# A change to a kernel

A Trainium2 kernel in Tile for eight cores. Each change is traced through the code before it is run; then its result is given, and at the end why.

## The inputs

From the reference program:

~~~python
D_MODEL = 1024
BATCH = 1
SEQ = 1024
DEPTH = 2
N_META = 16
ATT_HEAD_DIM = 64
ATT_HEADS = D_MODEL // ATT_HEAD_DIM
ATT_KV_HEADS = ATT_HEADS // 8
ATT_WIDTH = ATT_HEADS * ATT_HEAD_DIM
ATT_KV_WIDTH = ATT_KV_HEADS * ATT_HEAD_DIM
WINDOW = 128
ATT_BLOCK = 128
ROT_DIM = ATT_HEAD_DIM // 4
ROPE_THETA = 500000.0
M_HEADS = 4
M_V_DIM = D_MODEL // M_HEADS
M_QK_DIM = M_V_DIM // 2
M_WIDTH = M_HEADS * M_V_DIM
M_QK_WIDTH = M_HEADS * M_QK_DIM
CHUNK = 64
CONV_K = 4
MIX_WIDTH = ATT_WIDTH + M_WIDTH
SPLIT_SIZES = (ATT_WIDTH, ATT_KV_WIDTH, ATT_KV_WIDTH, ATT_WIDTH,
               M_QK_WIDTH, M_QK_WIDTH, M_WIDTH, M_HEADS, M_HEADS, M_WIDTH, M_WIDTH)
IN_WIDTH = sum(SPLIT_SIZES)
EPS = 1e-6
NEG = -1e30
kernel_name = "hymba_swa_sink_mlstm_hybrid"
_drawn_inputs = setup_float32
def setup_float32(seed: int = 0) -> dict:
    key = jax.random.key(0)
    ks = jax.random.split(key, 13)
    f32 = jnp.float32
    n = lambda k, shape, s: jax.random.normal(k, shape, f32) * s
    return {
        "x": n(ks[0], (BATCH, SEQ, D_MODEL), 1.0),
        "meta": n(ks[1], (N_META, D_MODEL), 1.0),
        "norm_g": 1.0 + n(ks[2], (DEPTH, D_MODEL), 0.02),
        "w_in": n(ks[3], (DEPTH, D_MODEL, IN_WIDTH), D_MODEL ** -0.5),
        "attn_q_norm_g": 1.0 + n(ks[4], (DEPTH, ATT_HEAD_DIM), 0.02),
        "attn_k_norm_g": 1.0 + n(ks[5], (DEPTH, ATT_HEAD_DIM), 0.02),
        "attn_sink": n(ks[6], (DEPTH, ATT_HEADS), 0.5),
        "mlstm_conv_w": n(ks[7], (DEPTH, CONV_K, 2 * M_QK_WIDTH), CONV_K ** -0.5),
        "mlstm_conv_b": n(ks[8], (DEPTH, 2 * M_QK_WIDTH), 0.02),
        "mlstm_b_i": n(ks[9], (DEPTH, M_HEADS), 0.1),
        "mlstm_b_f": jnp.linspace(3.0, 6.0, M_HEADS, dtype=f32)[None, :] + n(ks[10], (DEPTH, M_HEADS), 0.1),
        "mlstm_out_norm_g": 1.0 + n(ks[11], (DEPTH, M_WIDTH), 0.02),
        "w_out": n(ks[12], (DEPTH, MIX_WIDTH, D_MODEL), 0.5 * MIX_WIDTH ** -0.5),
    }
def setup_float32(seed=0):
    import zlib
    import numpy as np
    out = dict(_drawn_inputs(seed))
    spreads = {}
    factors = {'norm_g': 8.0,
     'attn_q_norm_g': 8.0,
     'attn_k_norm_g': 8.0,
     'attn_sink': 8.0,
     'mlstm_conv_b': 48.505,
     'mlstm_b_i': 64.0,
     'mlstm_out_norm_g': 8.0}
    for name, (base, spread) in spreads.items():
        noise = np.random.default_rng([zlib.crc32(name.encode()), seed]).standard_normal(out[name].shape)
        drawn = base * np.exp(spread * noise) if base else spread * noise
        out[name] = __import__('jax').numpy.asarray(drawn.astype(out[name].dtype))
    for name, factor in factors.items():
        out[name] = (out[name] * factor).astype(out[name].dtype)
    return out
def setup_inputs():
    return {k: jnp.asarray(v).astype(jnp.bfloat16) for k, v in setup_float32(0).items()}
~~~

## The kernel

This version passes the check below. Parts that the changes do not touch are left out, as marked.

~~~python
import math
from contextlib import nullcontext
import numpy as np
from concourse import mybir
import concourse.bass as bass
F = mybir.dt.float32
H = mybir.dt.float16
B = mybir.dt.bfloat16
U = mybir.dt.uint16
A = mybir.ActivationFunctionType
O = mybir.AluOpType
X = mybir.AxisListType.X
# ... lines 13 to 17 left out
NT = 9
# ... lines 19 to 21 left out
GROUPS = ((0, 1, 2, 3, 4), (5, 6, 7, 8))
def input_shard_spec():
    return {}
def _consts():
    t = np.arange(128)
    prev = np.where(t[None, :] > t[:, None], 0.0, -1e30)
    own = np.where(t[None, :] <= t[:, None], 0.0, -1e30)
    mk = np.zeros((128, 2, WD), np.float32)
    mk[:, 0, 0:128], mk[:, 0, 128:256] = prev, own
    mk[:, 1, 16:144], mk[:, 1, 144:272] = prev, own
    mk0 = np.full((128, 2, WD), -1e30, np.float32)
    mk0[:, 0, 257:273] = own[:, 0:16]
    mk0[:, 1, 0:16] = own[:, 0:16]
    maskT = np.where(t[:, None] <= t[None, :], 1e30, -1e30).astype(np.float32)
    pos = np.arange(1040, dtype=np.float32)
    inv = (500000.0 ** (-np.arange(0, 16, 2, dtype=np.float32) / 16)).astype(np.float32)
    ang = (pos[:, None] * inv[None, :]).astype(np.float32)
    c, s = np.cos(ang), np.sin(ang)
    rope = np.concatenate([c, c, -s, s], 1).astype(np.float32)
    rt = np.zeros((128, NT, 32), np.float32)
    rt[:16, 0] = rope[:16]
    for j in range(8):
        rt[:, j + 1] = rope[16 + 128 * j:16 + 128 * (j + 1)]
    oneh = np.zeros((8, 8), np.float32)
# ... lines 46 to 48 left out
    return mk, mk0, maskT, rt, oneh
def kernel(tc, ins, outs):
# ... lines 51 to 53 left out
    V, S, G, PE = nc.vector, nc.scalar, nc.gpsimd, nc.tensor
    D = nc.sync
# ... lines 56 to 59 left out
    mk_np, mk0_np, maskT_np, rt_np, oneh_np = _consts()
    def const(a, name, dt=None):
        return nc.inline_tensor(a.astype(dt) if dt else a, name=name)
    bf = ml_dtypes.bfloat16
    with tc.sbuf_pool(name="cst", bufs=1) as cp, tc.sbuf_pool(name="wk", bufs=2) as wp, \
            tc.psum_pool(name="ps", bufs=1) as pp:
        def ct(shape, dt, name):
            return cp.tile(shape, dt, name=name)
        def pa(shape, dt, name):
            return pp.tile(shape, dt, name=name, tag="A", bufs=3)
        def pb(shape, dt, name):
            return pp.tile(shape, dt, name=name, tag="B", bufs=3)
        NR = 56
        rows = ct([NR, 128], B, "rows")
        Ibf = ct([128, 128], B, "Ibf")
        xm = ct([16, 1024], B, "xm")
        xn = ct([128, 8 * (GA + GB)], U, "xn")
# ... lines 77 to 83 stand in the diff
        cb = ins["mlstm_conv_b"][:, :].rearrange("l (s c) -> l s c", s=2)
        for s in range(2):
            D.dma_start(rows[16 + 8 * s:24 + 8 * s, :], cw[:, s, bass.ds(hp * 128, 128)])
        D.dma_start(rows[32:36, :], cb[:, :, bass.ds(hp * 128, 128)].rearrange("l s c -> (l s) c"))
# ... lines 88 to 101 stand in the diff
        def load_w(l, part):
            wv = ins["w_in"][l].rearrange("(k p) c -> p k c", p=128)
            for (o, n, d) in ((pid * 128, 128, 0), (1024 + kvh * 64, 64, 128), (1152 + kvh * 64, 64, 192),
# ... lines 105 to 111 stand in the diff
        def load_wo(l):
            wv = ins["w_out"][l].rearrange("(k p) c -> p k c", p=128)
# ... lines 114 to 138 stand in the diff
        load_wo(0)
        load_if(1)
        load_w(1, slice(0, 9))
        load_wo(1)
        I16 = ct([128, 128], H, "I16")
        I32 = ct([128, 128], F, "I32")
        ones = ct([128, 272], H, "ones")
        oneb = ct([128, 1], B, "oneb")
        onef = ct([128, 128], F, "onef")
        neg = ct([128, 128], B, "neg")
        zf = ct([128, 128], F, "zf")
        nhalf = ct([128, 8], F, "nhalf")
        shI = ct([16, 128], H, "shI")
        shJ = ct([16, 128], H, "shJ")
        hT = ct([128, 4, 272], F, "hT")
        htok = ct([128, 2, 512], F, "htok")
        xT = ct([128, 8, 8, 128], B, "xT")
        xmT = ct([128, 8, 16], B, "xmT")
        Wlo = ct([128, 8, 192], H, "Wlo")
        W0h = W[0][:].bitcast(H)
# ... lines 159 to 162 left out
        kT = ct([128, 2, 1152], H, "kT")
        va = ct([128, NT, 64], H, "va")
        vm = ct([128, 128], H, "vm")
# ... lines 166 to 171 left out
        gsb = ct([128, 2, 128], F, "gsb")
        ssx = ct([128, NT], F, "ssx")
        rsB = ct([128, 1040], H, "rsB")
        def tn(j):
            return 16 if j == 0 else 128
        def c0(j):
            return 0 if j == 0 else 16 + 128 * (j - 1)
# ... lines 179 to 184 stand in the diff
                PE.transpose(xps[:, k, :], xtok[:, j, k * 128:(k + 1) * 128], Ibf[:])
            (e.tensor_copy if e is V else e.copy)(xT[:, j], xps[:])
        cols = ct([128, NR], F, "cols")
        gb16 = ct([128, 8], B, "gb16")
        Wif = [ct([128, 8, 2], H, f"wif{l}") for l in range(2)]
        diag = ct([128, 2, 2, 5, 128], H, "diag")
# ... lines 191 to 193 left out
        def make_if(l):
            tmp = wp.tile([128, 16, 4], F, name="wiftmp", bufs=1)
            V.tensor_tensor(tmp[:].rearrange("p (k s) h -> p k (s h)", s=2), Wif8[l][:],
                            oneh[:].unsqueeze(1).to_broadcast([128, 8, 8]), O.mult)
            wf = wp.tile([128, 8, 2], F, name="wff", bufs=1)
            V.tensor_reduce(wf[:].rearrange("p k s -> p (k s)"), tmp[:], X, O.add)
            if l == 0:
                V.tensor_tensor(Wif[l][:], wf[:], cols[:, 0:8].unsqueeze(2).to_broadcast([128, 8, 2]), O.mult)
            else:
                V.tensor_copy(Wif[l][:], wf[:])
# ... lines 204 to 209 stand in the diff
                    c = 16 + 8 * s + 4 * l + t if t < 4 else 32 + 2 * l + s
# ... lines 211 to 217 stand in the diff
            V.tensor_copy(gq2[:, :, 2, :], gqk[:, :, 1, :])
# ... lines 219 to 257 stand in the diff
            for g in range(2):
                for k in range(4):
                    PE.transpose(t[:, 4 * g + k, :], xo[:, g, 128 * k:128 * k + 128], Ibf[:])
            for k in range(4):
                PE.transpose(m[:, k, :], xmo[:, 128 * k:128 * k + 128], Ibf[0:16, 0:16])
            S.copy(hT[:, :, 16:144], t[:, 0:4, :])
            S.copy(hT[:, :, 144:272], t[:, 4:8, :])
            S.copy(hT[:, :, 0:16], m[:])
        def compute():
            class Layer:
                pass
            def make(l):
                L = Layer()
                last = l == 1
                cc = 16.0 if last else 1.0
                Wx = W[1][:] if last else W0h
# ... lines 274 to 288 left out
                def nl2(p, k):
                    if not last:
                        return xT[:, 2 * p:2 * p + 2, k, :]
                    if p < 2:
                        o, s0 = (k % 4) * 144 + 16, 4 * p + k // 4
                        return nxv[0][:, s0:s0 + 3:2, o:o + 128]
# ... lines 295 to 300 stand in the diff
                        v = nxf[g]
                        xi = 289 if g == 0 else 256
                        V.tensor_tensor(ssx[:, max(a, 1):a + n], v[:, 0::2, xi], v[:, 1::2, xi], O.add)
                        if g == 0:
                            V.tensor_tensor(ssx[:, 0:1], v[:, 0, 288:289], v[:, 1, 288:289], O.add)
                    ms = wp.tile([128, 8], F, name="ms")
# ... lines 307 to 319 stand in the diff
                        t = pb([128, 512], F, "rsb")
                        for j in js2:
# ... lines 322 to 334 stand in the diff
                        V.tensor_scalar(gsb[0:16, :, 0], gp[0:16, 0, :], rsT[0:16, 0, 0:1], None, O.mult)
                        V.tensor_tensor(gsb[:, :, 1:5], gp[:, 1:5, :].rearrange("p j s -> p s j"),
                                        rsT[:, 0, 1:5].unsqueeze(1).to_broadcast([128, 2, 4]), O.mult)
                    else:
                        V.tensor_tensor(gsb[:, :, 0:4], gp[:, 0:4, :].rearrange("p j s -> p s j"),
# ... lines 340 to 342 left out
                    L.gst = gst
                    PE.transpose(gr[:, 0, :], gsb[:, 0, :], I32[:])
                    PE.transpose(gr[:, 1, :], gsb[:, 1, :], I32[:])
                    def gt(name, n=128, dt=F, bufs=1):
                        return wp.tile([128, n], dt, name=name, tag={"Mr": "nax", "aw": "xf"}.get(name, name), bufs=bufs)
                    xf = gt("xf")
                    V.tensor_scalar(xf[:], gr[:, 1, :], biff[:, l, 1:2], None, O.add)
                    nax = gt("nax")
                    V.scalar_tensor_tensor(nax[:], xf[:], -1.0, xf[:], O.mult, O.min)
                    S.activation(nax[:], nax[:], A.Exp)
                    S.activation(nax[:], nax[:], A.Ln, bias=1.0)
                    if fill:
                        fill()
                    V.scalar_tensor_tensor(xf[:], xf[:], 0.0, nax[:], O.min, O.subtract)
                    Fc = gt("Fc")
                    V.tensor_tensor_scan(Fc[:], xf[:], zf[:], 0.0, O.add, O.add)
                    Gs = gt("Gs")
                    V.scalar_tensor_tensor(Gs[:], gr[:, 0, :], biff[:, l, 0:1], Fc[:], O.add, O.subtract)
# ... lines 361 to 363 left out
                def gates2(g):
                    a, n = GROUPS[g][0], len(GROUPS[g])
                    gst = L.gst
                    Fc, Gs, gm, gt = gst["Fc"], gst["Gs"], gst["gm"], gst["gt"]
                    gx = pb([128, 64], F, "gx")
                    PE.matmul(gx[0:1, 0:16], gm[:], I32[:, 0:16], start=True, stop=True)
                    PE.matmul(gx[0:1, 16:32], Fc[:, 127:128], I32[:, 0:16], start=True, stop=True)
                    gxs = wp.tile([1, 32], F, name="gxs", bufs=1)
# ... lines 372 to 378 left out
                    V.tensor_tensor_scan(rr[0:1, 1:n + 1], gxs[0:1, 0:n], gxs[0:1, 16:16 + n], init, O.max, O.add)
                    carry[0] = rr
                    gst.update(rr=rr)
                def gates3(g):
                    a, n = GROUPS[g][0], len(GROUPS[g])
                    gst = L.gst
                    Fc, Gs, gt, rr = gst["Fc"], gst["Gs"], gst["gt"], gst["rr"]
                    gx = pb([128, 64], F, "gx2")
                    PE.matmul(gx[:, 32:33], rr[:], I32[0:1, 0:1], start=True, stop=True)
# ... lines 388 to 391 left out
                    nM = gt("nM", bufs=2)
                    V.tensor_scalar(nM[:], Mr[:], -1.0, None, O.mult)
                    tk = wp.tile([128, 3, 128], F, name="tk", bufs=1)
                    G.tensor_scalar(tk[:, 0, :], Gs[:], LNLAM, None, O.add)
                    bw = gt("bw", 1)
                    V.tensor_scalar(bw[:], Mr[:, 127:128], -1.0, LNLAM, O.mult, O.add)
                    S.activation(tk[:, 1, :], Gs[:], A.Exp, bias=bw[:, 0:1])
                    V.tensor_tensor(Fc[:], nM[:], Fc[:], O.subtract)
                    V.tensor_scalar(Fc[:], Fc[:], THR, 80.0, O.add, O.min)
                    S.activation(tk[:, 2, :], Fc[:], A.Exp)
                    aw = gt("aw")
                    S.activation(aw[:], Mr[:], A.Exp, bias=rc[:, 0:1], scale=-1.0)
# ... lines 404 to 406 left out
                    V.tensor_scalar(dd[:], I32[:, 0:16], aw[:, 127:128], None, O.mult)
                    gst.update(tk=tk, dd=dd, nM=nM, a16=a16)
                def gates4(g):
                    a, n = GROUPS[g][0], len(GROUPS[g])
                    gst = L.gst
                    tk, dd, nM, a16 = gst["tk"], gst["dd"], gst["nM"], gst["a16"]
                    gk = pb([128, 4, 16], F, "gk")
                    for i in range(3):
                        PE.matmul(gk[:, i, :], tk[:, i, :], I32[:, 0:16], start=True, stop=True)
                    PE.matmul(gk[:, 3, :], onef[:], dd[:], start=True, stop=True)
                    V.tensor_copy(gtk[:, :, a:a + n], gk[:, :, 0:n])
                    rows_[g] = (nM, a16)
                def conv_in(p, s):
                    w = 272 if p == 0 else 256
                    b0 = c0(0 if p == 0 else 2 * p + 1)
                    z = pa([128, 272], F, "zcv")
                    wsl = Wx[:, :, 768 + 128 * s:896 + 128 * s]
                    o = w - 256
                    for k in range(8):
                        PE.matmul(z[:, o:w].rearrange("p (a b) -> p a b", b=128), wsl[:, k, :], nl2(p, k), start=k == 0, stop=k == 7)
                    if p == 0:
                        for k in range(8):
                            PE.matmul(z[:, 0:16], wsl[:, k, :], nl(0, k), start=k == 0, stop=k == 7)
                    V.tensor_tensor(xc[:, s, 3 + b0:3 + b0 + w], z[:, 0:w], rsB[:, b0:b0 + w], O.mult)
                def conv_out(p, s):
                    w = 272 if p == 0 else 256
                    b0 = c0(0 if p == 0 else 2 * p + 1)
                    z = pa([128, 272], F, "zcv2")
                    for t in range(4):
                        PE.matmul(z[:, 0:w], diag[:, l, s, t, :], xc[:, s, b0 + t:b0 + t + w], start=t == 0, stop=False)
                    PE.matmul(z[:, 0:w], diag[:, l, s, 4, :], ones[:, 0:w], start=False, stop=True)
# ... lines 438 to 448 stand in the diff
                    if lo:
                        V.memset(z[0:T, 0:128], 1.0)
                    z3 = z[0:T, 0:192].rearrange("p (h d) -> p h d", d=64)
                    sq = wp.tile([128, 3, 64], F, name="sqq", bufs=1)
                    S.activation(sq[0:T], z3, A.Square)
                    qg = wp.tile([128, 3, 64], F, name="qg")
                    V.tensor_tensor(qg[0:T], z3, gq2[0:T, l], O.mult)
                    S.activation(va[0:T, j, :], z[0:T, 192:256], A.Copy, scale=rsT[0:T, 0, j:j + 1])
                    ss = wp.tile([128, 4], F, name="ssq")
                    V.tensor_reduce(ss[0:T, 0:3], sq[0:T], X, O.add)
                    rs = wp.tile([128, 4], F, name="rsq")
                    G.tensor_scalar(rs[0:T, 0:3], ss[0:T, 0:3], 1.0 / 64, rsT[0:T, 2, j:j + 1], O.mult, O.add)
                    rs2 = wp.tile([128, 4], F, name="rsq2")
                    G.tensor_tensor(rs2[0:T, 0:3], rs[0:T, 0:3], nhalf[0:T, 0:3], O.pow)
                    cosb = rope[0:T, j, 0:16].unsqueeze(1).to_broadcast([T, 3, 16])
                    ra = wp.tile([128, 3, 16], F, name="ra")
                    rb = wp.tile([128, 3, 16], F, name="rb2")
                    G.tensor_tensor(ra[0:T], qg[0:T, :, 0:16], cosb, O.mult)
                    G.tensor_tensor(rb[0:T, :, 0:8], qg[0:T, :, 8:16], rope[0:T, j, 16:24].unsqueeze(1).to_broadcast([T, 3, 8]), O.mult)
                    G.tensor_tensor(rb[0:T, :, 8:16], qg[0:T, :, 0:8], rope[0:T, j, 24:32].unsqueeze(1).to_broadcast([T, 3, 8]), O.mult)
                    G.tensor_tensor(qg[0:T, :, 0:16], ra[0:T], rb[0:T], O.add)
                    st[j] = dict(qg=qg, rs2=rs2)
                def zq2(j):
                    T = tn(j)
                    qg, rs2 = st[j]["qg"], st[j]["rs2"]
                    qn = qnb[l][j % 2]
                    rsb = rs2[0:T, 0:3].unsqueeze(2).to_broadcast([T, 3, 64])
                    if last:
                        V.tensor_tensor(qn[0:T, 0:5:2, :], qg[0:T], rsb, O.mult)
                    else:
                        n32 = wp.tile([128, 3, 64], F, name="n32")
                        V.tensor_tensor(n32[0:T], qg[0:T], rsb, O.mult)
                        S.copy(qn[0:T, 0:5:2, :], n32[0:T])
                        G.tensor_tensor(qn[0:T, 1:6:2, :], n32[0:T], qn[0:T, 0:5:2, :], O.subtract)
                        G.tensor_copy(qn[0:T, 6, :], qn[0:T, 4, :])
                def zg(j):
                    T = tn(j)
                    z = pa([128, 512], F, "zg")
                    skip = last and j == 0
                    lo = 384 if skip else 0
                    for k in range(8):
                        PE.matmul(z[0:T, lo:512], nl(j, k), Wx[:, k, 256 + lo:768], start=k == 0, stop=k == 7)
                    if not skip:
                        th = wp.tile([128, 384], F, name="thg")
                        S.activation(th[0:T], z[0:T, 0:384], A.Tanh, scale=rsT[0:T, 1, j:j + 1])
                    S.activation(vaug[0:T, j, 0:128], z[0:T, 384:512], A.Copy, scale=rsT[0:T, 0, j:j + 1])
                    if skip:
                        return
                    ga = wp.tile([128, 256], H, name="ga", bufs=3)
                    gmm = wp.tile([128, 128], H, name="gmm", bufs=4)
                    V.scalar_tensor_tensor(ga[0:T], th[0:T, 0:256], 1.0, z[0:T, 0:256], O.add, O.mult)
                    V.scalar_tensor_tensor(gmm[0:T], th[0:T, 256:384], 1.0, ga[0:T, 128:256], O.add, O.mult)
                    st[j].update(ga=ga, gm=gmm)
                def qkT(j):
                    T = tn(j)
                    qn = qnb[l][j % 2]
                    nt = 3 if last else 4
                    t = pb([128, 4, 128], H, "qkt")
                    for i in range(nt):
                        o = 2 * i if i < 3 else 5
                        PE.transpose(t[:, i, 0:T], qn[0:T, o:o + 2, :].rearrange("p h d -> p (h d)"), I16[0:T, 0:T])
                    qT = wp.tile([128, 2, 128], H, name="qT")
                    S.copy(qT[:, :, 0:T], t[:, 0:2, 0:T])
                    V.tensor_copy(kT[:, 0:nt - 2, 128 * j:128 * j + T], t[:, 2:nt, 0:T])
                    st[j]["qT"] = qT
                    if j == 0:
                        vps = pb([128, 128], F, "vps")
                        PE.matmul(vps[:, 0:64], shI[:], va[0:16, 0, :], start=True, stop=True)
                        PE.matmul(vps[:, 64:128], shJ[:], va[0:16, 0, :], start=True, stop=True)
                        V.tensor_copy(vm[:], vps[:])
                def scores(j):
# ... lines 520 to 525 left out
                    for h in range(2):
                        s = pp.tile([128, WD], F, name="S", tag="S", bufs=2)
                        bd, mt = (0, 257) if h == 0 else (16, 0)
                        PE.matmul(s[0:T], Ibf[:, 0:T], mk0[:, h, :] if j == 0 else mk[:, l, h, :], start=True, stop=False, skip_group_check=True)
# ... lines 530 to 546 left out
                def PT(j):
                    T = tn(j)
                    if last and j == 0:
                        return
                    t = pb([128, 5, 128], H, "pt")
                    P = st[j]["P"]
                    PE.transpose(t[:, 4, 0:T], P[0:T, 161:289], I16[0:T, 0:T])
                    pt = wp.tile([128, 5, 128], H, name="ptS")
                    if j > 0:
                        for i, o in enumerate((0, 128, 289, 417)):
                            PE.transpose(t[:, i, :], P[:, o:o + 128], I16[:])
                        V.tensor_copy(pt[:], t[:, 0:5, :])
                    else:
                        V.tensor_copy(pt[:, 4, 0:T], t[:, 4, 0:T])
                    st[j]["pt"] = pt
                def pv(j):
                    if last and j == 0:
                        return
                    T = tn(j)
                    pt = st[j]["pt"]
                    o = pb([128, 128], F, "pvo")
                    PE.matmul(o[0:T, :], pt[:, 4, 0:T], vm[:], start=True, stop=j == 0, skip_group_check=True)
                    if j > 0:
                        for h in range(2):
                            for b in range(2):
                                PE.matmul(o[:, 64 * h:64 * h + 64], pt[:, 2 * h + b, :], va[:, j - 1 + b, :], start=False,
                                          stop=b == 1, skip_group_check=True)
                    y = st[j]["y"]
                    V.tensor_tensor(y[0:T, 0, :], o[0:T, :], st[j]["gr"][0:T].rearrange("p h d -> p (h d)"), O.mult)
                def ml1(j):
                    if last and j == 0:
                        return
                    T = tn(j)
                    c = slice(c0(j), c0(j) + T)
                    g = 0 if j < 5 else 1
                    nM, a16 = rows_[g]
                    i = j - 5 * g
                    m = pa([128, 3, 128], F, "m")
                    PE.matmul(m[0:T, 1, 0:T], I32[:, i:i + 1].to_broadcast([128, T]), nM[:, 0:T], start=True, stop=True)
                    PE.matmul(m[0:T, 0, 0:T], qk[:, 1, c], qk[:, 0, c], start=True, stop=True)
                    if j > 0:
                        PE.matmul(m[:, 2, 0:T], I16[:, i:i + 1].to_broadcast([128, 128]), a16[:, 0:T], start=True, stop=True)
                    ar = wp.tile([128, 128], F, name="ar")
                    V.scalar_tensor_tensor(ar[0:T, 0:T], m[0:T, 1, 0:T], gtk[0:T, 0, j:j + 1], maskT[0:T, 0:T], O.add, O.min)
                    S.activation(ar[0:T, 0:T], ar[0:T, 0:T], A.Exp)
                    es = wp.tile([128, 128], H, name="es")
                    V.tensor_tensor(es[0:T, 0:T], ar[0:T, 0:T], m[0:T, 0, 0:T], O.mult)
                    st[j]["es"] = es
                    if j > 0:
                        qa = wp.tile([128, 128], H, name="qa")
                        V.tensor_tensor(qa[:], qk[:, 0, c], m[:, 2, :], O.mult)
                        st[j]["qa"] = qa
                def ml2(j):
                    T = tn(j)
                    if not (last and j == 0):
# ... lines 602 to 610 left out
                        jk = wp.tile([128, 128], F, name="jk", bufs=1)
                        dst = wp.tile([128, 1], F, name="ssm")
# ... lines 613 to 627 left out
                def yT(j, jk_=None):
                    t = pb([128, 3, 128], H, "yt")
                    doy = j is not None and not (last and j == 0)
                    if doy:
                        T = tn(j)
                        y = st[j]["y"]
                        for i in range(2):
                            PE.transpose(t[:, i, 0:T], y[0:T, i, :], I16[0:T, 0:T])
                    if jk_ is not None:
                        Tk = tn(jk_)
                        PE.transpose(t[0:Tk, 2, :], qk[:, 1, c0(jk_):c0(jk_) + Tk], I16[:])
                        kw = wp.tile([128, 128], H, name="kw", bufs=3)
                        S.activation(kw[0:Tk], t[0:Tk, 2, :], A.Copy, scale=gtk[0:Tk, 1, jk_:jk_ + 1])
                        st[jk_]["kw"] = kw
                    if not doy:
                        return
                    if j < 5:
                        v = snd[0][:].bitcast(H)[:, :, 0:288].rearrange("p s (c t) -> p s c t", c=2)
                    else:
                        v = snd[1][:].bitcast(H)[:, :, 0:256].rearrange("p s (c t) -> p s c t", c=2)
                    if j == 0:
                        for i in range(2):
                            V.tensor_copy(v[:, :, i, 0:16], t[:, i, 0:16].unsqueeze(1).to_broadcast([128, 8, 16]))
                    else:
                        a, o = (j - 1, 16) if j < 5 else (j - 5, 0)
                        for i in range(2):
                            V.tensor_copy(v[:, 2 * a + i, :, o:o + 128], t[:, 0:2])
                def a2a(g):
                    tile_mesh_alltoall_device(tc, rcv[g][:], snd[g][:], replica_groups=RG, stream=f"a2a{l}{g}")
                ex = {}
                def op_a(g):
# ... lines 659 to 672 left out
                def op_m(g):
                    r2 = ex[g]
                    rh = rcv[g][:].bitcast(H)
                    nt = 2 if g == 0 else 1
                    mix = wp.tile([128, 8, 144], H, name="mixm", tag="mixm", bufs=1)
# ... lines 678 to 680 left out
                    for b in range(2):
                        rb = pa([128, 2, 144], F, "rbm")
                        for i in range(2):
                            hd = 2 * b + i
                            if lo < xo_:
                                for q in range(2):
                                    PE.matmul(rb[:, i, 0:16], r2[:, q, hd, 0:1].to_broadcast([128, 128]), Ibf[:, 0:16], start=q == 0, stop=q == 1)
                            for q in range(2):
                                PE.matmul(rb[:, i, xo_:wid], r2[:, q, hd, nt - 1:nt].to_broadcast([128, 128]), Ibf[:], start=q == 0, stop=q == 1)
                        for i in range(2):
                            for q in range(2):
                                k = 4 * b + 2 * i + q
                                V.scalar_tensor_tensor(mix[:, k, lo:wid], rh[:, k, wid + lo:2 * wid], cols[:, 36 + 8 * l + k:37 + 8 * l + k],
                                                       rb[:, i, lo:wid], O.mult, O.mult)
                    ex[g] = (rh, mix, lo, wid)
                def op_b(g):
                    if not last:
                        rh, mix, lo, wid = ex[g]
                    else:
                        rh, lo, wid = rcv[g][:].bitcast(H), 16 - 16 * g, 144 - 16 * g
                    def mkk(k):
                        return rh[:, k, lo:wid] if k < 8 else ex[g][1][:, k - 8, lo:wid]
                    if not last:
                        hs = slice(0, 144) if g == 0 else slice(144, 272)
                        nw = wid
                        pay = wp.tile([128, GA if g == 0 else GB], U, name="pay", tag="pay", bufs=1)
                        sq = wp.tile([128, 4, 144], B, name="sqh", bufs=1)
                        ph = pay[:, 0:4 * nw].bitcast(H).rearrange("p (k t) -> p k t", k=4)
                        for b in range(2):
# ... lines 710 to 715 left out
                            V.scalar_tensor_tensor(hv, y[:, :, 0:nw], 64.0, hv, O.mult, O.add)
                            S.activation(sq[:, 2 * b:2 * b + 2, 0:nw], hv, A.Square)
                            V.tensor_tensor(ph[:, 2 * b:2 * b + 2, :], hv, gh[:, 2 * b:2 * b + 2].unsqueeze(2).to_broadcast([128, 2, nw]), O.mult)
                        ex[g] = (pay, sq)
                    else:
                        po = wp.tile([128, 512], B, name="po")
# ... lines 722 to 725 left out
                        for q in range(nq):
                            y = pa([128, 512], F, "yf")
                            for k in range(16):
                                if k == 8 and q == 0:
                                    op_m(g)
                                PE.matmul(y[:, 0:n], mkk(k), Wo[1][:, k, n * q:n * q + n], start=k == 0, stop=k == 15)
                            V.scalar_tensor_tensor(po[:, n * q:n * q + n], y[:, 0:n], 64.0, htok[:, g, n * q:n * q + n], O.mult, O.add)
                            eq = eo[:, 8 * n * q:8 * n * q + 8 * n].rearrange("p (r d) -> p r d", r=8)
                            tile_mesh_allgather_device(tc, eq, po[:, n * q:n * q + n], "R P F -> S P R F", replica_groups=RG, stream=f"ago{g}{q}")
                            ev = eq.rearrange("p (a h) d -> p a h d", h=2)
                            for h in range(2):
                                (D if h == 0 else S).dma_start(ov[:, :, h, n * q:n * q + n], ev[:, :, h, :])
                def op_c(g):
# ... lines 739 to 741 left out
                    for i in range(n):
                        o = 16 * i if g == 0 else 0
                        for k in range(4):
                            PE.matmul(t[:, i:i + 1], sq[:, k, o:o + 128], oneb[:], start=k == 0, stop=k == 3)
                    q0 = 288 if g == 0 else 256
                    V.tensor_copy(pay[:].bitcast(F)[:, q0:q0 + n], t[:, 0:n])
                    dst = nxA if g == 0 else nxB
                    tile_mesh_allgather_device(tc, dst, pay[:], "R P F -> S P R F", replica_groups=RG, stream=f"agh{g}")
                def h_tok(g):
                    o = 16 if g == 0 else 144
                    t = pa([128, 4, 128], F, "ht")
# ... lines 753 to 759 stand in the diff
                    hooks = dict(hooks)
                    fence = [None]
                    def at(n):
                        for f in hooks.get(n, ()):
                            fence[0] = f() or fence[0]
                    pairs = {0: ((0, 0), (0, 1)), 2: ((1, 0),), 3: ((1, 1),), 5: ((2, 0), (2, 1)), 6: ((3, 0),), 7: ((3, 1),)}.get(i, ())
                    zq(i)
                    if i >= 1:
                        scores(i - 1)
# ... lines 769 to 771 left out
                    for q in pairs:
                        conv_in(*q)
                    at(1)
                    zg(i)
                    zq2(i)
                    at(2)
                    with tc.issue_after(fence[0].ins) if fence[0] is not None else nullcontext():
                        if i >= 1:
                            PT(i - 1)
                        for q in pairs:
                            conv_out(*q)
                        if i >= 1:
                            ml1(i - 1)
                            yT(i - 2 if i >= 2 else None, i - 1)
                        qkT(i)
                        if i >= 1:
                            pv(i - 1)
                    at(3)
                L.it = it
                return L
            L0, L1 = make(0), make(1)
            def c(f, *a):
# ... lines 794 to 840 stand in the diff
                L0.scores(8)
                L0.ml2(7)
                L0.ml1(8)
                L0.PT(8)
                L0.yT(7)
                L0.pv(8)
                L0.ml2(8)
                L0.yT(8)
                L0.a2a(1)
                L1.scale(0)
                L1.gates(0)
                L1.zq(0)
                L1.conv_in(0, 0)
                L1.gates2(0)
                L1.conv_in(0, 1)
                L1.gates3(0)
                L1.zg(0)
                L1.zq2(0)
                L1.conv_out(0, 0)
                L1.conv_out(0, 1)
                L1.gates4(0)
                L1.qkT(0)
                L1.it(1, (2, [c(L0.op_a, 1)]), (3, [c(L0.op_m, 1)]))
                L1.it(2, (0, [c(L0.op_b, 1)]), (2, [c(L0.op_c, 1)]))
                L1.it(3, (1, [c(L1.h_tok, 0)]))
                L1.it(4, (1, [c(L1.h_tok, 1)]))
                L1.scale(1)
                L1.gates(1)
                L1.it(5, (1, [c(L1.gates2, 1)]), (3, [c(L1.gates3, 1)]))
                L1.it(6, (2, [c(L1.gates4, 1)]))
                L1.a2a(0)
                L1.it(7, (2, [c(L1.op_a, 0)]))
                L1.it(8)
                L1.scores(8)
                L1.ml2(7)
                L1.ml1(8)
                L1.op_b(0)
                L1.PT(8)
                L1.yT(7)
                L1.ml2(8)
                L1.pv(8)
                L1.yT(8)
                L1.a2a(1)
                L1.op_a(1)
                L1.op_b(1)
        compute()
~~~

## The check

Each version is built for the chip and then run in the instruction-level simulator with its race detector on. The run must end, and the outputs must be finite and agree with the reference within bounds. A version can fail by a data race, a semaphore race, a deadlock, NaN or inf, wrong values, a read of memory that it has not written, or a refusal by the build. The simulator fills memory that was never written with NaN and refuses most reads of bytes that still belong to an earlier tile. Tile gives a tile its slot at its first write; tiles of one tag take their slots in the order in which the code first writes them, while other ready work may be reordered; a deadlock over slots is found when the kernel is built.

## Change 1, to the kernel above

~~~diff
--- before.py
+++ after.py
@@ -77,7 +77,8 @@
         xtok = xn[:, 0:8192].bitcast(B).rearrange("p (j d) -> p j d", j=8)
         xd = ins["x"][0].rearrange("(j p) d -> p j d", p=128)
         S.dma_start(Ibf[:], const(np.eye(128), "c_ibf", bf)[:, :])
-        D.dma_start(xtok[:, 0, :], xd[:, 0, :])
+        for j in range(4):
+            D.dma_start(xtok[:, j, :], xd[:, j, :])
         S.dma_start(rows[0:16, :], ins["norm_g"][:, :].rearrange("l (k p) -> (l k) p", p=128))
         S.dma_start(rows[36:52, :], ins["mlstm_out_norm_g"][:, :].rearrange("l (k p) -> (l k) p", p=128))
         cw = ins["mlstm_conv_w"][:, :, :].rearrange("l t (s c) -> (l t) s c", s=2)
@@ -88,14 +89,12 @@
         D.dma_start(rows[52:56, :], ins["norm_g"][1, bass.ds(hf * 512, 512)].rearrange("(k p) -> k p", p=128))
         oneh = ct([128, 8], F, "oneh")
         D.dma_start(oneh[:], const(oneh_np, "c_oneh")[bass.ds(pid, 1), :].squeeze(0).partition_broadcast(128))
-        D.dma_start(xtok[:, 1:3, :], xd[:, 1:3, :])
         S.dma_start(xm[:], ins["meta"][:, :])
-        D.dma_start(xtok[:, 3:4, :], xd[:, 3:4, :])
         W = [ct([128, 8, 1024], B, f"W{l}") for l in range(2)]
         Wif8 = [ct([128, 8, 8], B, f"Wif8{l}") for l in range(2)]
         snd = [ct([128, 8, FA], U, "sndA"), ct([128, 8, FB], U, "sndB")]
         rcv = [ct([128, 8, FA], U, "rcvA"), ct([128, 8, FB], U, "rcvB")]
-        wqk = rcv[0][:].rearrange("p a b -> p (a b)")[:, 0:1536].bitcast(B).rearrange("p (k c) -> p k c", k=8)
+        wqk = rcv[0][:].rearrange("p a b -> p (a b)")[:, 0:2048].bitcast(B).rearrange("p (k c) -> p k c", k=8)
         sB = snd[1][:].rearrange("p a b -> p (a b)").bitcast(B)
         xo, xmo = sB[:, 0:1024].rearrange("p (g d) -> p g d", g=2), sB[0:16, 1024:1536]
         Wo = [ct([128, 16, 512], B, f"Wo{l}") for l in range(2)]
@@ -105,7 +104,7 @@
                               (2304 + hp * 128, 128, 768), (2816 + hp * 128, 128, 896),
                               (1280 + pid * 128, 128, 256), (5384 + pid * 128, 128, 384),
                               (4360 + pid * 128, 128, 512), (3328 + pid * 128, 128, 640))[part]:
-                dst = wqk if l == 0 and d < 192 else W[l][:]
+                dst = wqk if l == 0 and d < 256 else W[l][:]
                 D.dma_start(dst[:, :, d:d + n], wv[:, :, bass.ds(o, n)])
         def load_if(l):
             D.dma_start(Wif8[l][:], ins["w_in"][l].rearrange("(k p) c -> p k c", p=128)[:, :, 4352:4360])
@@ -114,25 +113,21 @@
             for q in range(4):
                 D.dma_start(Wo[l][:, 4 * q:4 * q + 4, :], wv[:, 4 * q:4 * q + 4, bass.ds(hf * 512, 512)])
         load_if(0)
+        load_w(0, slice(0, 3))
         bif = ct([128, 2, 2], B, "bif")
         D.dma_start(bif[:, :, 0:1], ins["mlstm_b_i"][:, bass.ds(hp, 1)].partition_broadcast(128))
         D.dma_start(bif[:, :, 1:2], ins["mlstm_b_f"][:, bass.ds(hp, 1)].partition_broadcast(128))
-        load_w(0, slice(0, 4))
-        load_w(0, slice(4, 6))
+        load_w(0, slice(3, 5))
         gqk = ct([128, 2, 2, 64], B, "gqk")
-        G.dma_start(gqk[:, :, 0, :], ins["attn_q_norm_g"][:, :].partition_broadcast(128))
-        G.dma_start(gqk[:, :, 1, :], ins["attn_k_norm_g"][:, :].partition_broadcast(128))
         rope = ct([128, NT, 32], F, "rope")
-        G.dma_start(rope[:], const(rt_np, "c_rope")[:, :, :])
-        load_w(0, slice(6, 9))
+        load_w(0, slice(7, 9))
+        load_w(0, slice(5, 7))
         D.dma_start(xtok[:, 4:8, :], xd[:, 4:8, :])
         maskT = ct([128, 128], F, "maskT")
         mks = ct([128, 3, 2, WD], B, "mks")
         mk, mk0 = mks[:, 0:2], mks[:, 2]
-        G.dma_start(mks[:], const(np.stack([mk_np, mk_np, mk0_np], 1), "c_mk", bf)[:, :, :, :])
         sinkb = ct([128, 2, 2], B, "sinkb")
         D.dma_start(sinkb[:], ins["attn_sink"][:, bass.ds(pid * 2, 2)].partition_broadcast(128))
-        G.dma_start(maskT[:], const(maskT_np, "c_maskT")[:, :])
         for g in range(2):
             D.dma_start(xo[:, g, :], ins["x"][0, bass.ds(512 * g + hp * 128, 128), bass.ds(hf * 512, 512)])
         D.dma_start(xmo, ins["meta"][:, bass.ds(hf * 512, 512)])
@@ -179,6 +174,9 @@
         def sqx(j):
             jk = wp.tile([128, 1152], B, name="jkx", tag="mixm", bufs=1)[:, 0:1024]
             S.activation(jk, xtok[:, j, :], A.Square, accum_out=ssx[:, j + 1:j + 2])
+        def sqv(src, dst, T):
+            jv = Wlo[:].bitcast(B).rearrange("p k c -> p (k c)")[0:T, 0:1024]
+            V.tensor_tensor_reduce(jv, src, src, 1.0, 0.0, O.mult, O.add, accum_out=dst)
         def xpose(j, e):
             xps = pa([128, 8, 128], B, "xps")
             for k in range(8):
@@ -204,6 +202,9 @@
         def scale_w(d, n):
             for k in range(8):
                 V.tensor_scalar(W0h[:, k, d:d + n], (wqk if d == 0 else W[0][:])[:, k, d:d + n], cols[:, k:k + 1], None, O.mult)
+        def scale_s(d, n):
+            for k in range(8):
+                S.activation(W0h[:, k, d:d + n], W[0][:, k, d:d + n], A.Copy, scale=cols[:, k:k + 1])
         def make_diag(l):
             for s in range(2):
                 for t in range(5):
@@ -211,7 +212,7 @@
                     G.tensor_scalar(diag[:, l, s, t, :], I16[:], cols[:, c:c + 1], 1.0, O.mult, O.mult)
         def make_wlo(ks):
             for k in ks:
-                V.scalar_tensor_tensor(Wlo[:, k, :], wqk[:, k, :], cols[:, k:k + 1], W0h[:, k, 0:192], O.mult, O.subtract)
+                G.scalar_tensor_tensor(Wlo[:, k, :], wqk[:, k, 0:192], cols[:, k:k + 1], W0h[:, k, 0:192], O.mult, O.subtract)
         def make_gq():
             for i in range(2):
                 V.tensor_scalar(gq2[:, :, i, :], gqk[:, :, 0, :], 0.125, None, O.mult)
@@ -219,39 +220,45 @@
         def prologue():
             for t_, v_ in ((nhalf, -0.5), (ssx, 1.0)):
                 V.memset(t_[:], v_)
-            for t_, v_ in ((gsb, 0.0), (va, 0.0), (vm, 0.0)):
-                G.memset(t_[:], v_)
+            G.memset(vm[:], 0.0)
             G.memset(xc[:, :, 0:3], 0.0)
             G.memset(vaug[:, :, 128:130], 1.0)
+            G.memset(va[:], 0.0)
             tw = wp.tile([128, 8], F, name="tw", bufs=1)
             S.activation(tw[:], nhalf[:], A.Exp)
-            for t_, v_ in ((ones, 1.0), (oneb, 1.0), (onef, 1.0), (neg, -1e30), (zf, 0.0), (shI, 0.0), (shJ, 0.0)):
+            for t_, v_ in ((shI, 0.0), (shJ, 0.0), (gsb, 0.0), (onef, 1.0), (zf, 0.0), (neg, -1e30)):
                 V.memset(t_[:], v_)
+            V.memset(kT[:].bitcast(F), 0.0)
+            G.dma_start(gqk[:, :, 0, :], ins["attn_q_norm_g"][:, :].partition_broadcast(128))
+            G.dma_start(gqk[:, :, 1, :], ins["attn_k_norm_g"][:, :].partition_broadcast(128))
+            G.dma_start(rope[:], const(rt_np, "c_rope")[:, :, :])
+            G.memset(ones[:], 1.0)
+            G.memset(oneb[:], 1.0)
             V.tensor_copy(I16[:], Ibf[:])
-            V.tensor_copy(I32[:], Ibf[:])
-            V.tensor_copy(shI[:, 96:112], Ibf[0:16, 0:16])
-            V.tensor_copy(shJ[:, 112:128], Ibf[0:16, 0:16])
             xpose(0, V)
             sqx(0)
+            xpose(1, V)
+            sqx(1)
+            V.tensor_copy(I32[:], Ibf[:])
             cps = pb([128, NR], B, "cps")
             PE.transpose(cps[:], rows[:], Ibf[0:NR, 0:NR])
             xmp = pb([128, 8, 16], B, "xmp")
             for k in range(8):
                 PE.transpose(xmp[:, k, :], xm[:, k * 128:(k + 1) * 128], Ibf[0:16, 0:16])
+            sqv(xm[:], ssx[0:16, 0:1], 16)
             V.tensor_copy(cols[:], cps[:])
-            V.tensor_copy(gb16[:], cps[:, 0:8])
             V.tensor_copy(xmT[:], xmp[:])
-            jk = wp.tile([128, 1152], B, name="jkx", tag="mixm", bufs=1)[:, 0:1024]
-            S.activation(jk[0:16], xm[:], A.Square, accum_out=ssx[0:16, 0:1])
-            xpose(1, V)
-            sqx(1)
             xpose(2, V)
-            sqx(2)
-            make_if(0)
+            sqv(xtok[:, 2, :], ssx[:, 3:4], 128)
             xpose(3, V)
             sqx(3)
+            make_diag(0)
+            make_if(0)
+        def small():
             V.tensor_copy(biff[:], bif[:])
             make_gq()
+            V.tensor_copy(shI[:, 96:112], Ibf[0:16, 0:16])
+            V.tensor_copy(shJ[:, 112:128], Ibf[0:16, 0:16])
         def own_x():
             t = pa([128, 8, 128], B, "xop")
             m = pb([128, 4, 16], B, "xmop")
@@ -295,6 +302,9 @@
                     o, s0 = (k % 4) * 128, 4 * (p - 2) + k // 4
                     return nxv[1][:, s0:s0 + 3:2, o:o + 128]
                 def scale(g):
+                    scale_a(g)
+                    scale_b(g)
+                def scale_a(g, fill=None):
                     js = GROUPS[g]
                     a, n = js[0], len(js)
                     if last:
@@ -307,13 +317,19 @@
                     r0 = wp.tile([128, 8], F, name="r0")
                     V.tensor_scalar(ms[:, 0:n], ssx[:, a:a + n], 1.0 / 1024, 1e-6, O.mult, O.add)
                     G.tensor_tensor(r0[:, 0:n], ms[:, 0:n], nhalf[:, 0:n], O.pow)
+                    if fill:
+                        fill()
                     r16 = wp.tile([128, 8], H, name="r16")
+                    L.r16 = r16
                     V.tensor_scalar(r16[:, 0:n], r0[:, 0:n], cc, None, O.mult)
                     V.tensor_scalar(rsT[:, 0, a:a + n], r0[:, 0:n], cc, None, O.mult)
                     V.tensor_scalar(rsT[:, 1, a:a + n], r0[:, 0:n], cc / 2, None, O.mult)
                     V.tensor_scalar(rsT[:, 2, a:a + n], ms[:, 0:n], 1e-6 / cc ** 2, None, O.mult)
                     V.scalar_tensor_tensor(rsT[:, 3, a:a + n], ms[:, 0:n], 128.0 / cc, r0[:, 0:n], O.mult, O.mult)
                     V.tensor_scalar(rsT[:, 4, a:a + n], r0[:, 0:n], cc / 256, None, O.mult)
+                def scale_b(g):
+                    js, r16 = GROUPS[g], L.r16
+                    a = js[0]
                     for js2 in ((0, 1, 2), (3, 4)) if g == 0 else (js,):
                         w = sum(tn(j) for j in js2)
                         b0 = c0(js2[0])
@@ -322,13 +338,19 @@
                             o = c0(j) - b0
                             PE.matmul(t[:, o:o + tn(j)], r16[:, j - a:j - a + 1].to_broadcast([128, 128]), I16[:, 0:tn(j)], start=True, stop=True)
                         V.tensor_copy(rsB[:, b0:b0 + w], t[:, 0:w])
-                def gates(g, fill=None):
+                def gates(g):
+                    gates_p(g)
+                    gates_q(g)
+                def gates_p(g):
                     js = GROUPS[g]
                     a, n = js[0], len(js)
                     gp = pb([128, 5, 2], F, "gp")
+                    L.gp = gp
                     for j in js:
                         for k in range(8):
                             PE.matmul(gp[0:tn(j), j - a, :], nl(j, k), Wif[l][:, k, :], start=k == 0, stop=k == 7)
+                def gates_q(g, fill=None):
+                    gp = L.gp
                     if g == 0:
                         V.memset(gsb[:, 0, 0:1], -1e30)
                         V.memset(gsb[:, 1, 0:1], 60.0)
@@ -438,11 +460,13 @@
                     th = wp.tile([128, 272], F, name="thc")
                     S.activation(th[:, 0:w], z[:, 0:w], A.Tanh, scale=0.5)
                     V.scalar_tensor_tensor(qk[:, s, b0:b0 + w], th[:, 0:w], 1.0, z[:, 0:w], O.add, O.mult)
-                def zq(j):
+                def zq(j, mid=None):
                     T = tn(j)
                     z = pa([128, 256], F, "zq")
                     lo = 128 if last and j == 0 else 0
                     for k in range(8):
+                        if mid and k == 4:
+                            mid()
                         PE.matmul(z[0:T, lo:256], nl(j, k), Wx[:, k, lo:256], start=k == 0, stop=k == 7 and last, skip_group_check=True)
                         if not last:
                             PE.matmul(z[0:T, 0:192], nl(j, k), Wlo[:, k, :], start=False, stop=k == 7, skip_group_check=True)
@@ -753,7 +777,7 @@
                     for k in range(4):
                         PE.transpose(t[:, k, :], hT[:, k, o:o + 128], I32[:])
                     S.copy(htok[:, g, :].rearrange("p (k t) -> p k t", k=4), t[:])
-                for f in (scale, gates, gates2, gates3, gates4, a2a, op_a, op_m, op_b, op_c, h_tok,
+                for f in (scale, scale_a, scale_b, gates, gates_p, gates_q, gates2, gates3, gates4, a2a, op_a, op_m, op_b, op_c, h_tok,
                           zq, zq2, zg, conv_in, conv_out, qkT, scores, PT, pv, ml1, ml2, yT):
                     setattr(L, f.__name__, f)
                 def it(i, *hooks):
@@ -794,47 +818,60 @@
                 return lambda: f(*a)
             with tc.manual_schedule(engines={ET.PE, ET.DVE, ET.Activation, ET.Pool}):
                 prologue()
-                L0.scale(0)
-                make_diag(0)
-                L0.gates(0, lambda: scale_w(0, 192))
-                make_wlo(range(4))
+                L0.gates_p(0)
+                def hilo():
+                    scale_w(0, 256)
+                    make_wlo(range(8))
+                L0.scale_a(0, hilo)
+                def mid():
+                    L0.scale_b(0)
+                    small()
+                    L0.gates_q(0, lambda: scale_w(768, 256))
+                L0.zq(0, mid)
+                scale_s(512, 256)
+                G.dma_start(mks[:], const(np.stack([mk_np, mk_np, mk0_np], 1), "c_mk", bf)[:, :, :, :])
+                G.dma_start(maskT[:], const(maskT_np, "c_maskT")[:, :])
+                L0.conv_in(0, 0)
                 L0.gates2(0)
-                make_wlo(range(4, 8))
-                scale_w(192, 64)
+                L0.conv_in(0, 1)
                 L0.gates3(0)
-                L0.zq(0)
-                scale_w(768, 256)
-                L0.conv_in(0, 0)
-                L0.conv_in(0, 1)
-                L0.gates4(0)
                 L0.zq2(0)
+                scale_w(256, 256)
+                L0.zq(1)
                 L0.conv_out(0, 0)
                 L0.conv_out(0, 1)
+                L0.gates4(0)
                 V.tensor_copy(mk[:, :, 0, 256:257], sinkb[:, :, 0:1])
                 V.tensor_copy(mk[:, :, 1, 272:273], sinkb[:, :, 1:2])
                 V.tensor_copy(mk0[:, 0, 256:257], sinkb[:, 0, 0:1])
                 V.tensor_copy(mk0[:, 1, 272:273], sinkb[:, 0, 1:2])
-                G.memset(kT[:], 0.0)
                 L0.qkT(0)
-                scale_w(256, 512)
                 L0.zg(0)
+                L0.scores(0)
+                L0.zg(1)
+                L0.zq2(1)
                 G.memset(snd[0][:], 0)
+                L0.PT(0)
+                L0.ml1(0)
+                L0.yT(None, 0)
+                L0.qkT(1)
+                L0.pv(0)
             with tc.manual_schedule(engines={ET.PE}):
                 def xt(*js):
                     for j in js:
                         xpose(j, S)
                         sqx(j)
-                L0.it(1, (0, [c(xt, 4, 5)]), (3, [c(xt, 6, 7)]))
-                L0.scale(1)
                 V.tensor_scalar(gh[:], cols[:, 52:56], 1.0 / 16, None, O.mult)
                 for i in range(2):
                     G.memset(qnb[1][i][:], 0.0)
                 make_diag(1)
-                L0.it(2, (3, [own_x, c(make_if, 1)]))
+                L0.it(2, (0, [c(xt, 4, 5)]), (3, [c(xt, 6, 7)]))
+                L0.scale(1)
+                make_if(1)
                 L0.it(3, (1, [c(L0.gates, 1)]))
                 L0.it(4, (1, [c(L0.gates2, 1)]), (3, [c(L0.gates3, 1)]))
                 L0.it(5, (2, [c(L0.gates4, 1)]))
-                L0.it(6)
+                L0.it(6, (3, [own_x]))
                 L0.a2a(0)
                 L0.it(7, (2, [c(L0.op_a, 0)]), (3, [c(L0.op_m, 0)]))
                 L0.it(8, (0, [c(L0.op_b, 0)]), (2, [c(L0.op_c, 0)]))
~~~

### Trace

1. Hunks in order.
 - Loads: xtok 0–3 go one by one. `wqk` grows from 1536 to 2048 elements of `rcv[0]`. The d=192 part goes to `wqk`. The `load_w` slices are reordered.
 - Pool DMAs (`gqk`, `rope`, `mks`, `maskT`) move later.
 - New `sqv` (scratch in `Wlo`) and `scale_s` (ScalarE). `make_wlo` goes to GpSimd.
 - Prologue: memsets move between engines, the `gb16` copy goes, `make_diag(0)` comes in, and `small` is split off.
 - `scale` becomes `scale_a`/`scale_b`, `gates` becomes `gates_p`/`gates_q`, and `zq` takes `mid`.
 - Main order: `it(1)` is written out by hand, `xt` moves to `it(2)`, `own_x` to `it(6)`.

2. Does `wqk` fit? `rcv[0]` is `[128, 8, FA]`, and `yT` slices `0:288` of the like-shaped `snd[0]` per slot, so FA is at least 288. That gives 8·288 = 2304 elements, and 2048 fit. The view is `[128, 8, 256]`, and the parts 0:128, 128:192 and 192:256 fill it. `scale_w(0, 256)` picks `wqk` because d == 0, and `make_wlo` reads `0:192`. `W[0][:, :, 0:256]` is no longer loaded for layer 0, but its only readers go through `W0h`, which `scale_w(0,256)` writes. No hole.

3. Are all nine weight parts loaded and scaled? Slices 0:3, 3:5, 7:9 and 5:7 cover 0–8. Columns 768:1024 are scaled in the fill of `gates_q`, 512:768 by `scale_s`, 256:512 by `scale_w(256, 256)`. First readers: `zq(0)` needs 0:256, written by `hilo`; `conv_in(0,0)` and `conv_in(0,1)` need 768:1024, after `mid`; `zg(0)` needs 256:768, after both. `scale_s` reads bf16 and writes fp16 on the same bytes, element for element of equal size, as `scale_w` does; a `[128,1]` scale operand is legal for ACTIVATE.

4. Is `sqv` sound? `Wlo` is 8·192 = 1536 two-byte elements and 1024 are used. Its two writers are in the prologue; `make_wlo` rewrites all of `Wlo` later, and Tile orders that write-after-write. The accumulator goes to fp32 `ssx`: meta to `[0:16, 0:1]`, tile 2 to column 3, as `sqx(2)` gave `j + 1` = 3. Columns 1, 2 and 4 come from `sqx(0)`, `sqx(1)`, `sqx(3)`, so `scale_a(0)` reads 0:5 complete. All operands start at partition 0 in SBUF, so the quadrant hang does not arise. The argument order (scale, scalar, op0, op1) cannot be confirmed from printed lines.

5. GpSimd `make_wlo`: bf16 `wqk`, fp32 column, fp16 `W0h`, fp16 out, all in SBUF. The Trainium skill bars GpSimd from PSUM only, and none is here. `W0h` 0:256 is written by VectorE earlier in the same `hilo`; each GpSimd op gets its dependency from Tile.

6. Prologue names. `small` copies into `shI` and `shJ` after their VectorE memsets, and before `vps` in `qkT(0)`. `biff` and `gq2` are written in `small`, ahead of `gates_q` in `mid` and ahead of the `gq2` read in `zq(0)`. `kT` as fp32 is `[128, 2, 576]`, the whole tile, zeroed before `qkT(0)`. `diag` needs `I16` and `cols`, both written earlier. `ones` is zero-dependency work before `conv_out`. `gqk` and `rope` DMAs are issued before their readers; `mks` before the `sinkb` copies and `scores(0)`; `maskT` before `ml1(0)`. No printed line reads `gb16`; lines 191–193 and others are unseen.

7. Does the interleaving in `zq(0, mid)` break accumulation? `zq` opens its bank at k = 0. At k = 4 `mid` writes `rsb` twice and `gr`, which are other live tiles and so other banks; `first_mm` clears bits only in its own bank by the PSUM rules. The group then continues with start=False. Tag A's slot of `zq` stays held, and `mid` takes no tag A tile.

8. Tag B slots in that stretch: `cps`, `xmp`, `gp` are three. `cps` and `xmp` were copied out by VectorE, so rsb(0,1,2) and rsb(3,4) take their slots while `gp` waits. Can `gr` block? The `gsb` operations on `gp` precede the `gr` transposes, and the `rsB` copies precede those too, so a slot frees whichever is chosen (assuming `gr` is tag B; its line is left out). VectorE needs only PE results emitted earlier: `gp` from `gates_p`, `rsb` and `gr` from within `mid`. No cycle between PE and VectorE forms.

9. Names after the split. `scale_b` defines `a`, `js` and takes `L.r16`; `gates_q` takes `L.gp`. `gates_q` no longer defines `a`, `n`, `js`. Printed lines in it use literals (`1:5`, `0:4`, `biff[:, l, ...]`); lines 340–342 and 361–363 are left out and decide the rest. The new function names are in the `setattr` list, and `gates` is no longer called with a fill.

10. Hand-written first trips against `it(1)`: its pieces were zq(1), scores(0), zg(1), zq2(1), PT(0), ml1(0), yT(None,0), qkT(1), pv(0), with no conv pairs for i = 1. All nine appear. zq(1) follows zq2(0), so `qg` and `rs2` (two buffers) are consumed in step. scores(0) follows `qkT(0)` and `zg(0)`; ml1(0) and yT follow `gates4(0)`, which writes `gtk` and `rows_`. `qnb` alternates 0 and 1. In tag A, zg(0) and zg(1) each have their readers emitted before `m`.

11. `xt` in `it(2)`: conv pair p = 1 uses `xT` 2 and 3, already there; tiles 4–7 are first needed by `scale(1)` and `it(5)`. xt(6,7) at hook 3 of `it(2)` precedes `scale(1)`. `own_x` at hook 3 of `it(6)` reads `xo` inside `snd[1]`; in `it(6)` yT(4) writes `snd[0]`, and the first writes over `snd[1]`, by ml2(5) and yT(5), are in `it(7)`. `hT` is first needed by `op_b` in `it(8)`. This moved read stays ahead of its overwrite.

12. Weighing. No printed line yields a race, a stale read or a cycle. The riskiest new access is the `Wlo` scratch of `sqv`, closed by `make_wlo(range(8))` rewriting it before `zq(0)`; next is `own_x` reading `snd[1]`, closed by the first overwrite coming only in `it(7)`. What remains is builder acceptance of `tensor_tensor_reduce` and GpSimd `scalar_tensor_tensor`, and the unseen lines of `gates_q`. The version is expected to pass.

Verdict before the run: it passes the check (chance of passing: 82 in 100).

### Result

The version was refused by the build.

~~~text
ValueError: I-369: Engine Pool is invalid for TensorScalarPtr instruction. Must be DVE. A scalar_tensor_tensor runs only on the Vector engine (DVE), and the compiler refuses the program. Use nc.vector.scalar_tensor_tensor
~~~

## Trying a fix

The build refuses a TensorScalarPtr instruction on Pool and says that a `scalar_tensor_tensor` runs only on the Vector engine. One printed line issues it elsewhere: `G.scalar_tensor_tensor(Wlo[:, k, :], ...)` in `make_wlo`, which the change moved from `V` to `G`; `hilo` calls it for all eight k. Step 5 judged the move by memory access alone and found no PSUM operand. That is true but does not decide whether the engine has the form, which step 12 left open. The repair has to issue the same product and difference on VectorE, keeping the narrowed source `wqk[:, k, 0:192]` that the wider `wqk` needs. Splitting it into two GpSimd operations would need a scratch tile. Every other printed `scalar_tensor_tensor` is on `V`; the printed `G` computations use `tensor_scalar`, `tensor_tensor`, `tensor_copy` or `memset`.

~~~diff
--- before.py
+++ after.py
@@ -213,5 +213,5 @@
         def make_wlo(ks):
             for k in ks:
-                G.scalar_tensor_tensor(Wlo[:, k, :], wqk[:, k, 0:192], cols[:, k:k + 1], W0h[:, k, 0:192], O.mult, O.subtract)
+                V.scalar_tensor_tensor(Wlo[:, k, :], wqk[:, k, 0:192], cols[:, k:k + 1], W0h[:, k, 0:192], O.mult, O.subtract)
         def make_gq():
             for i in range(2):
~~~

The operation returns to the engine that accepted it before the change. On VectorE it follows `scale_w(0, 256)` and the `sqv` scratch writes in program order, and precedes the `rsB` copies; it waits for no later TensorE work, so no cycle and no new space arise. A second fault may have been hidden: `tensor_tensor_reduce` in `sqv`, or a name that the left-out lines of `gates_q` still take from `gates`. Those leave a moderate risk. Chance of passing: 75 in 100.

The patched version passed the check.

The run confirms that `make_wlo` on `V` is accepted and that nothing behind the refusal fails the check, so the forecast's worries about `tensor_tensor_reduce` and the left-out lines of `gates_q` did not come true; the patched version was not run on a chip. The patch cures the fault. It gives up only the move of this computation to GpSimd. The printed code shows no other place to mend.

## Why change 1 failed

Which engine has an operation is a question apart from which memory that engine reaches. `scalar_tensor_tensor` is a VectorE operation; the rule comes from the build's message, and the run with only the engine prefix restored bears it out. Before the change, the `V` prefix in `make_wlo` kept the line within that rule.

On a chip. The build refuses this version, so no program exists and nothing reaches a chip.

The trace in hindsight. Step 5 went wrong. It rested on "The Trainium skill bars GpSimd from PSUM only, and none is here", so it checked the memory of the operands and assumed that the engine has the operation. The printed code gave a hint, not proof: each other printed `scalar_tensor_tensor` is on `V`. Step 12 named "GpSimd `scalar_tensor_tensor`" as open, yet the verdict forecast a pass.

Step 4 left the `tensor_tensor_reduce` arguments open; the patched version keeps that call and passes. Step 9 left open whether the left-out lines of `gates_q` lack a name; the run raises none.

Step 11 names a reader too late: after `scale(1)`, tiles 4–7 are read not first in `it(5)` but by `gates(1)` at hook 1 of `it(3)`, whose matmuls take `nl(j, k)` for j from 5 to 8. Both `xt` calls are in `it(2)`, ahead of that, so the step's conclusion stands.

To carry over. When a change moves an instruction to another engine, check that the engine has that very operation, apart from whether its operands lie in memory it can reach. A `scalar_tensor_tensor` belongs on VectorE, not on Pool.
